# A change to a kernel

A Trainium2 kernel in raw Bass. Each change is traced through the code before it is run; then its result is given, and at the end why.

## The inputs

From the reference program:

~~~python
D_MODEL = 1024
BATCH = 1
SEQ = 512
DEPTH = 2
CHUNK = 64
MIX_WIDTH = D_MODEL
GMLP_WIDTH = MIX_WIDTH // 2
GMLP_GROUPS = 4
GMLP_GROUP_DIM = GMLP_WIDTH // GMLP_GROUPS
GMLP_BLOCK = 128
DIFF_WIDTH = MIX_WIDTH - GMLP_WIDTH
DIFF_HEADS = 4
DIFF_VDIM = DIFF_WIDTH // DIFF_HEADS
DIFF_QK_DIM = DIFF_VDIM // 2
ROPE_THETA = 10000.0
QBLK = 128
FFN_HIDDEN = int(math.ceil(8 * D_MODEL / 3 / 256)) * 256
Q_WIDTH = DIFF_HEADS * 2 * DIFF_QK_DIM
K_WIDTH = DIFF_HEADS * 2 * DIFF_QK_DIM
IN_WIDTH = 2 * GMLP_WIDTH + Q_WIDTH + K_WIDTH + DIFF_WIDTH
NORM_EPS = 1e-6
NEG_INF = -1e30
kernel_name = "hybrid_gmlp_diffattn_sandwich"
_drawn_inputs = setup_inputs
def setup_inputs(seed: int = 0) -> dict:
    key = jax.random.key(seed)
    ks = jax.random.split(key, 24)
    f32 = jnp.float32
    nrm = lambda k, shape, scale: jax.random.normal(k, shape, f32) * scale
    gain = lambda k, shape: 1.0 + 0.05 * jax.random.normal(k, shape, f32)
    return {
        "x": jax.random.normal(ks[0], (BATCH, SEQ, D_MODEL), f32),
        "pre_mix_g": gain(ks[1], (DEPTH, D_MODEL)),
        "w_in": nrm(ks[2], (DEPTH, D_MODEL, IN_WIDTH), D_MODEL ** -0.5),
        "gmlp_ln_g": gain(ks[3], (DEPTH, GMLP_WIDTH)),
        "gmlp_ln_b": nrm(ks[4], (DEPTH, GMLP_WIDTH), 0.02),
        "gmlp_ws": nrm(ks[5], (DEPTH, GMLP_GROUPS, GMLP_BLOCK, GMLP_BLOCK), GMLP_BLOCK ** -0.5),
        "gmlp_b": gain(ks[6], (DEPTH, GMLP_GROUPS, GMLP_BLOCK)),
        "lambda_q1": nrm(ks[7], (DEPTH, DIFF_QK_DIM), 0.1),
        "lambda_k1": nrm(ks[8], (DEPTH, DIFF_QK_DIM), 0.1),
        "lambda_q2": nrm(ks[9], (DEPTH, DIFF_QK_DIM), 0.1),
        "lambda_k2": nrm(ks[10], (DEPTH, DIFF_QK_DIM), 0.1),
        "subln_g": gain(ks[11], (DEPTH, DIFF_VDIM)),
        "w_out": nrm(ks[12], (DEPTH, MIX_WIDTH, D_MODEL), MIX_WIDTH ** -0.5),
        "post_mix_g": gain(ks[13], (DEPTH, D_MODEL)),
        "pre_ffn_g": gain(ks[14], (DEPTH, D_MODEL)),
        "w_gate_up": nrm(ks[15], (DEPTH, D_MODEL, 2 * FFN_HIDDEN), D_MODEL ** -0.5),
        "w_down": nrm(ks[16], (DEPTH, FFN_HIDDEN, D_MODEL), FFN_HIDDEN ** -0.5),
        "post_ffn_g": gain(ks[17], (DEPTH, D_MODEL)),
    }
def setup_inputs(seed=0):
    import zlib
    import numpy as np
    out = dict(_drawn_inputs(seed))
    spreads = {}
    factors = {'gmlp_ln_b': 5.784, 'lambda_q2': 3.848}
    for name, (base, spread) in spreads.items():
        noise = np.random.default_rng([zlib.crc32(name.encode()), seed]).standard_normal(out[name].shape)
        drawn = base * np.exp(spread * noise) if base else spread * noise
        out[name] = __import__('jax').numpy.asarray(drawn.astype(out[name].dtype))
    for name, factor in factors.items():
        out[name] = (out[name] * factor).astype(out[name].dtype)
    return out
~~~

## The kernel

This version passes the check below. Parts that the changes do not touch are left out, as marked.

~~~python
import math
from contextlib import ExitStack
import numpy as np
import concourse.bass as bass
from concourse import mybir
F32 = mybir.dt.float32
F32R = mybir.dt.float32r
BF16 = mybir.dt.bfloat16
ALU = mybir.AluOpType
ACT = mybir.ActivationFunctionType
AX_X = mybir.AxisListType.X
P = 128
EPS = 1e-6
NEG_INF = -1e30
def trunk(nc, x, pre_mix_g, w_in, gmlp_ln_g, gmlp_ln_b, gmlp_ws, gmlp_b, lambda_q1, lambda_k1, lambda_q2,
          lambda_k2, subln_g, w_out, post_mix_g, pre_ffn_g, w_gate_up, w_down, post_ffn_g, rope, out):
    L, D, IN = w_in.shape
    S = x.shape[1]
    FF = w_down.shape[1]
    KT = D // P
    ST = S // P
    G = gmlp_ws.shape[1]
    H = G
    HD = lambda_q1.shape[1]
    CH = 64
    FT = FF // P
    SCALE = HD ** -0.5
    NS = H * ST
    HALF = D // 2
    U0, V0, Q0, K0, A0 = 0, G * P, 2 * G * P, 3 * G * P, 4 * G * P
    assert L == 2 and (S, ST, KT, IN, FT) == (512, 4, 2 * G, 5 * G * P, 22) and 2 * HD == P
    C_VG, C_QK, C_VA, C_QK2, C_U, C_OUT, C_GU = 0, 2, 4, 6, 8, 10, 14
    C_DOWN = C_GU + FT
# ... lines 34 to 39 stand in the diff
    QK_BANKS = [4, 5, 6, 7, 0, 1, 0, 1]
    LN_G, LN_B, SUBLN, NPAR = 0, 4, 8, 9
    LAM_INIT = [0.8 - 0.6 * math.exp(-0.3 * l) for l in range(L)]
    ctx = ExitStack()
    with ctx:
        def sb(name, shape, dt=F32, stack=ctx):
# ... lines 46 to 52 stand in the diff
        w_hi = sb("w_hi", [P, 2, 2, CE], F32R)
        w_lo = sb("w_lo", [P, 2, 2, CE], F32R)
        with ExitStack() as mixers:
            v_gate = sb("v_gate", [P, ST, G * P], stack=mixers)
            v_att = sb("v_att", [P, ST, H * P], stack=mixers)
            swap = sb("swap", [P, 2, S], stack=mixers)
            scratch = sb("scratch", [P, 2, D], stack=mixers)
            attnT = sb("attnT", [P, 2048], stack=mixers)
            k_rot = sb("k_rot", [P, H, S], stack=mixers)
            uT = sb("uT", [P, G, S], stack=mixers)
            o_rows = sb("o_rows", [P, ST, H * P], stack=mixers)
            ws = sb("ws", [P, G, P], stack=mixers)
            trig = sb("trig", [P, 2, S], stack=mixers)
            ya_hi = sb("ya_hi", [P, G, S], F32R, mixers)
            wsT = sb("wsT", [P, G, P], stack=mixers)
            g_bias = sb("g_bias", [P, G, P], stack=mixers)
            add_t = sb("add_t", [P, G, P], stack=mixers)
            q_rot = sb("q_rot", [P, H, S], stack=mixers)
            ya_lo = sb("ya_lo", [P, G, S], F32R, mixers)
# ... lines 72 to 79 stand in the diff
        par = sb("par", [P, L, NPAR + 1])
        neg_lam = sb("neg_lam", [P, L])
# ... lines 82 to 107 left out
        par_rows = o_rows[:, 0, 0:P]
        lam_in = o_rows[:, 1, 0:4 * L * HD].rearrange("p (v l d) -> p v l d", v=4, l=L)
        lam_prod = o_rows[:, 2, 0:2 * L * HD].rearrange("p (v l d) -> p v l d", v=2, l=L)
# ... lines 111 to 122 stand in the diff
        gain0_spread = sem("gain0_spread")
        gpost_landed = sem("gpost_landed")
# ... lines 125 to 136 left out
        w_hi_ready = sem("w_hi_ready")
        w_ready = sem("w_ready")
        w_done = sem("w_done")
# ... lines 140 to 142 left out
        xn_ready = sem("xn_ready")
        xn_turned = sem("xn_turned")
        xg_hi_ready = sem("xg_hi_ready")
        xg_ready = sem("xg_ready")
# ... lines 147 to 155 left out
        x_ready = sem("x_ready")
# ... lines 157 to 195 left out
        gm_ready = sem("gm_ready")
        gm_added = sem("gm_added")
# ... lines 198 to 222 stand in the diff
            return t.rearrange("p (k c) -> p k c", k=KT)
        def wide(t):
# ... lines 225 to 229 left out
        def col_half(r):
            return slice(r * P, (r + 1) * P)
        block = ctx.enter_context(nc.Block())
        def weights_of(l, c, h):
# ... lines 234 to 238 left out
            if c < C_U:
                col, head = QK_TILES[2 * (c - C_QK if c < C_VA else c - C_QK2 + 2) + h]
                return tall, w_in_v[l, :, :, col + head * P:col + (head + 1) * P]
            if c < C_OUT:
                col = U0 + (2 * (c - C_U) + h) * P
                return tall, w_in_v[l, :, :, col:col + P]
            if c < C_GU:
                half, part = divmod(c - C_OUT, 2)
                k = 4 * part + 2 * h
                return wide, w_out_v[l, :, k:k + 2, half * HALF:(half + 1) * HALF]
            if c < C_DOWN:
                col = (c - C_GU) * P + h * FF
                return tall, w_gu_v[l, :, :, col:col + P]
            half, k = divmod(4 * (c - C_DOWN) + 2 * h, FT)
            return wide, w_dn_v[l, :, k:k + 2, half * HALF:(half + 1) * HALF]
        @block.sync
        def _(sp):
            x_view = x[0].rearrange("(r p) d -> r p d", p=P)
# ... lines 257 to 263 stand in the diff
                for h in range(2):
                    load_half(l, c, h)
            def load_gain(dst, src, landed):
                sp.dma_start(dst, src.partition_broadcast(P)).then_inc(landed, 16)
            def load_tables(l):
                sp.dma_start(trig[:, :, :], rope.rearrange("t p s -> p t s")).then_inc(tables_landed, 16)
                sp.dma_start(ws[:, :, :], gmlp_ws[l].rearrange("g t s -> t g s")).then_inc(tables_landed, 16)
                sp.dma_start(g_bias[:, :, :], gmlp_b[l].partition_broadcast(P)).then_inc(tables_landed, 16)
            def load_x(r):
                sp.dma_start(x_rows[:, r, :], x_view[r]).then_inc(x_landed[r], 16)
# ... lines 274 to 287 left out
            for n, v in enumerate((lambda_q1, lambda_q2, lambda_k1, lambda_k2)):
                sp.dma_start(lam_in[:, n, :, :], v.partition_broadcast(P)).then_inc(lam_landed, 16)
            for l in range(L):
# ... lines 291 to 293 left out
                else:
                    load(l, 0)
                    load(l, 1)
                    load(l, 2)
                    sp.wait_ge(w_done, upto(l - 1, LAST, 1))
                    load_tables(l)
                load(l, 3)
                load(l, 4)
# ... lines 302 to 314 stand in the diff
                d = slice(half * HALF, (half + 1) * HALF)
                sp.wait_ge(x_ready, 8 * (2 * L - 1) + n + 1)
                sp.dma_start(out[0, r * P:(r + 1) * P, d], x_rows[:, r, d]).then_inc(out_stored, 16)
            sp.wait_ge(out_stored, 16 * 2 * ST)
        @block.gpsimd
        def _(pool):
            tt = nc.gpsimd.tensor_tensor
# ... lines 322 to 325 left out
            def low(l, c, h):
                hi, lo = high_low(l, c, h)
                pool.wait_ge(w_hi_ready, upto(l, c, h))
                for piece in (slice(0, CE // 2), slice(CE // 2, CE)):
                    last = tt(lo[:, piece], raw_half(l, c, h)[:, piece], hi[:, piece].bitcast(F32), ALU.subtract)
                last.then_inc(w_ready, 1)
            def gated(l, g):
                pool.wait_ge(gm_added, G * l + g + 1)
                pool.wait_ge(u_gelu, G * l + g + 1)
                u = uT[:, g, :].rearrange("p (n t) -> p n t", n=ST)
                tt(u, u, v_gate[:, :, g * P:(g + 1) * P], ALU.mult).then_inc(ya_mul, 1)
# ... lines 337 to 342 stand in the diff
                        low(l, c, h)
                gated(l, 0)
                gated(l, 1)
                low(l, C_OUT + 1, 0)
# ... lines 347 to 349 left out
                gated(l, 3)
# ... lines 351 to 357 stand in the diff
        def _(pe):
            mm, tr = nc.tensor.matmul, nc.tensor.transpose
            def product(o, stat, mov, first, last):
                mm(o, stat[0], mov[0], start=first, stop=False)
                mm(o, stat[1], mov[0], start=False, stop=False)
                return mm(o, stat[0], mov[1], start=False, stop=last)
            def turn_rows(group, r):
                for half in range(2):
                    pe.wait_ge(xn_ready, 8 * group + 2 * r + half + 1)
                    for k in range(4):
                        at = half * HALF + k * P
# ... lines 369 to 375 stand in the diff
                                   (xg_hi[:, k, cols], xg_lo[:, k, cols]), k == 0, k == KT - 1)
                return last
# ... lines 378 to 384 stand in the diff
                return last
            def value_rows(l, c, c0, rows, into, row_ready, row_done, halves=range(2)):
                for h in halves:
                    k0 = 4 * (c - c0) + 2 * h
                    for r in rows:
# ... lines 390 to 394 left out
                        if rows[-1] == ST - 1 and r == ST - 1:
                            last.then_inc(w_done, 1)
# ... lines 397 to 457 left out
            def qk_half(l, n, ks):
# ... lines 459 to 467 left out
                if ks[-1] == KT - 1:
                    last.then_inc(w_done, 1)
            def u_half(l, t, ks):
# ... lines 471 to 476 left out
                if ks[-1] == KT - 1:
                    last.then_inc(w_done, 1)
            def y_left(r):
                cols = col_half(r)
                return lambda k: ((ya_hi[:, k, cols], ya_lo[:, k, cols]) if k < G else
                                  (xg_hi[:, k, cols], xg_lo[:, k, cols]))
            def out_k(l, k):
# ... lines 484 to 488 left out
                for r in (2, 3, 0, 1) if k == 0 else range(ST):
                    if k == 0 and r == 2:
# ... lines 491 to 497 stand in the diff
                        last.then_inc(w_done, 1)
                    elif k == KT - 1:
                        last.then_inc(y_a_done, 1)
# ... lines 501 to 507 stand in the diff
                        last.then_inc(w_done, 1)
                    elif k == KT - 1:
                        last.then_inc(y_b_done, 1)
# ... lines 511 to 521 stand in the diff
                half, k = divmod(4 * (c - C_DOWN) + 2 * h, FT)
                last = wide_part(l, c, h, 4 * half + r, hid_left(r), range(k, k + 2), 0, FT - 1)
                if r == last_row:
                    last.then_inc(w_done, 1)
                elif k + 2 == FT:
                    last.then_inc(y_b_done if half else y_a_done, 1)
# ... lines 528 to 541 left out
            for l in range(L):
                group = 2 * l
                def gate_row_ready(c, r):
                    pe.wait_ge(xg_ready, 8 * group + 2 * r + c - C_VG + 1)
# ... lines 546 to 666 left out
                for k in range(5, KT):
                    out_k(l, k)
                group = 2 * l + 1
                for r in range(2):
# ... lines 671 to 698 stand in the diff
                    down_rows(l, r)
                if l < L - 1:
# ... lines 701 to 706 left out
        def _(act):
            fn = nc.scalar.activation
            act.dma_start(gpre_row, pre_mix_g[0:1, :]).then_inc(gain0_landed, 16)
            def high(l, c, h):
                n = NC * l + c
                act.wait_ge(raw_landed[n % 2][h], 16 * (n // 2 + 1))
                if home[l, c] is None:
                    if c == C_GU:
# ... lines 715 to 722 stand in the diff
                    high(l, c, h)
            def root_of_row(group, r):
                fn(junk[:, :], x_rows[:, r, :], ACT.Square, accum_out=ssq_x[:, r:r + 1]).then_inc(ssq_x_ready, 1)
                act.wait_ge(ssq_x_ready, ST * group + r + 1)
                fn(root_x[:, r:r + 1], ssq_x[:, r:r + 1], ACT.Sqrt, scale=1.0 / D, bias=eps[:, :])\
                    .then_inc(root_x_ready, 1)
            def xg_high(group, r, halves=range(2)):
                for half in halves:
                    act.wait_ge(xn_turned, 8 * group + 2 * r + half + 1)
                    fn(xg_hi[:, 4 * half:4 * half + 4, col_half(r)], b_tr[4 * half + r][:, :, :], ACT.Copy)\
                        .then_inc(xg_hi_ready, 1)
            def square_a(b, l, r):
                if r < ST - 1:
                    act.wait_ge(y_a_done, 3 * b + r + 1)
                else:
                    act.wait_ge(w_done, upto(l, C_OUT + 1, 1) if b % 2 == 0 else upto(l, C_DOWN + 5, 0))
                if r >= 2:
                    act.wait_ge(ssq_a_ready, ST * b + r - 1)
                fn(junk[:, r % 2 * HALF:(r % 2 + 1) * HALF], bank[r][:, :], ACT.Square, accum_out=ssq_a[:, r:r + 1]).then_inc(ssq_a_ready, 1)
            def root_of_branch(b, l, r):
                if r < ST - 1:
                    act.wait_ge(y_b_done, 3 * b + r + 1)
                else:
                    act.wait_ge(w_done, upto(l, C_OUT + 3, 1) if b % 2 == 0 else upto(l, LAST, 1))
                if r == 0:
                    act.wait_ge(ssq_a_ready, ST * (b + 1))
                fn(junk[:, 0:HALF], bank[4 + r][:, :], ACT.Square, accum_out=ssq_b[:, r:r + 1])\
                    .then_inc(ssq_b_ready, 1)
                if r == 0:
                    act.wait_ge(bias_a_ready, b + 1)
# ... lines 753 to 758 stand in the diff
                    if r == 2:
                        xg_high(group, 0)
                    if r == ST - 1:
                        both_high(*second)
# ... lines 763 to 765 left out
                    act.wait_ge(x_ready, 8 * b + 2 * r + 2)
# ... lines 767 to 787 left out
            for l in range(L):
                def gate_gelu(r):
                    if r < ST - 1:
                        act.wait_ge(vg_done, 3 * l + r + 1)
                    else:
                        act.wait_ge(w_done, upto(l, C_VG + 1, 1))
                    if r == 0:
                        act.wait_ge(w_done, upto(l, C_VG, 1))
                    fn(v_gate[:, r, :], bank[r][:, :], ACT.Gelu).then_inc(vg_gelu, 1)
# ... lines 797 to 955 left out
                both_high(l, 13)
# ... lines 957 to 974 stand in the diff
                        for r in range(ST):
# ... lines 976 to 982 left out
        def _(dve):
            tt, ts, stt, copy = (nc.vector.tensor_tensor, nc.vector.tensor_scalar, nc.vector.scalar_tensor_tensor,
# ... lines 985 to 987 left out
            def norm_row(group, r):
# ... lines 989 to 991 left out
                for half in range(2):
                    d = slice(half * HALF, (half + 1) * HALF)
                    if group == 0:
                        dve.wait_ge(gain0_spread, half + 1)
                    stt(xn[:, r % 2, d], x_rows[:, r, d], rs_x[:, r:r + 1],
                        gpre[:, d] if group else bank[3 + 4 * half][:, :], ALU.mult, ALU.mult)\
                        .then_inc(xn_ready, 1)
            def xg_low(group, r):
                for half in range(2):
                    t = slice(4 * half, 4 * half + 4)
                    dve.wait_ge(xg_hi_ready, 8 * group + 2 * r + half + 1)
                    tt(xg_lo[:, t, col_half(r)], b_tr[4 * half + r][:, :, :], xg_hi[:, t, col_half(r)].bitcast(F32),
                       ALU.subtract).then_inc(xg_ready, 1)
            def gain_a(b):
                dve.wait_ge(gpost_landed, 16 * (b + 1))
                for r in range(ST):
                    dve.wait_ge(ssq_a_ready, ST * b + r + 1)
                    tt(bank[r][:, :], bank[r][:, :], gpost[:, 0:HALF], ALU.mult).then_inc(y_a_gained, 1)
                ts(bias_a[:, :], ssq_a[:, :], 1.0 / D, EPS, ALU.mult, ALU.add).then_inc(bias_a_ready, 1)
            def residual(b, r):
                dve.wait_ge(ssq_b_ready, ST * b + r + 1)
                tt(bank[4 + r][:, :], bank[4 + r][:, :], gpost[:, HALF:D], ALU.mult).then_inc(y_b_gained, 1)
                dve.wait_ge(root_y_ready, ST * b + r + 1)
# ... lines 1015 to 1020 stand in the diff
                stt(x_rows[:, r, HALF:D], bank[4 + r][:, :], rs_y[:, r:r + 1], x_rows[:, r, HALF:D], ALU.mult, ALU.add)\
                    .then_inc(x_ready, 1)
# ... lines 1023 to 1045 left out
            tt(lam_prod, lam_in[:, 0:2, :, :], lam_in[:, 2:4, :, :], ALU.mult).then_inc(lam_steps, 1)
            dve.wait_ge(lam_steps, 1)
            nc.vector.tensor_reduce(lam_sum[:, :, :], lam_prod, AX_X, ALU.add).then_inc(lam_ready, 1)
            for l in range(L):
                def rotate(n):
                    col, h = QK_TILES[n]
# ... lines 1052 to 1189 left out
                scale_head(H - 1)
# ... lines 1191 to 1206 stand in the diff
                    gain_a(2 * l + 1)
                    for r in range(ST):
# ... lines 1209 to 1235 left out
~~~

## The check

Each version is built for the chip and then run in the instruction-level simulator with its race detector on. The run must end, and the outputs must be finite and agree with the reference within bounds. A version can fail by a data race, a semaphore race, a deadlock, NaN or inf, wrong values, a read of memory that it has not written, or a refusal by the build. The simulator fills memory that was never written with NaN and refuses most reads of bytes that still belong to an earlier tile. The race detector takes semaphore waits and drains, with what follows from them, as order. Queue order serves between TensorE's matmuls and transposes, except in the row-tile case below; on another engine it does not order a compute instruction's write after an earlier compute instruction's read, whatever the distance. It also counts as data races, when nothing orders them, two engines on one PSUM bank and 32-partition quadrant, reads included; two matmuls from different row tiles of one tiling mode into one bank and quadrant; and two Pool instructions in which different Q7 cores both read or both write the same 16 partitions, the cores being counted from each operand's start partition. A wait on an engine's compute instruction covers its earlier compute instructions. Most reads of SBUF or PSUM bytes last written under another tensor's name are refused, padding included.

## Change 1, to the kernel above

~~~diff
--- before.py
+++ after.py
@@ -34,6 +34,11 @@
     NC = C_DOWN + 2 * FT // 4
     CE = 1024
     LAST = NC - 1
+    F0 = 2
+    B11, T1, B21, T3, T4, T2, B22 = range(7)
+    SLOTS, SE = 8, 512
+    SETS = [(0, 4, 5), (1, 6, 7)]
+    T_BANKS = {T1: 2, T2: 3}
     SC_BANKS = [(2, 3), (4, 5)]
     T_BANK, O_BANK = 6, 7
     QK_TILES = [(K0, 0), (Q0, 0), (K0, 1), (Q0, 1), (K0, 2), (Q0, 2), (K0, 3), (Q0, 3)]
@@ -46,7 +51,11 @@
             return stack.enter_context(nc.sbuf_tensor(name, shape, dt))
         def sem(name):
             return ctx.enter_context(nc.semaphore(name))
-        x_rows = sb("x_rows", [P, ST, D])
+        with ExitStack() as rows:
+            x_rows = sb("x_rows", [P, ST, D], stack=rows)
+            gpost = sb("gpost", [P, D], stack=rows)
+            gpre = sb("gpre", [P, D], stack=rows)
+        s_part = sb("s_part", [P, 6, 4, 256], F32R)
         xg_hi = sb("xg_hi", [P, KT, S], F32R)
         xg_lo = sb("xg_lo", [P, KT, S], F32R)
         raw = sb("raw", [P, 2, 2, CE])
@@ -72,8 +81,7 @@
         hid_hi = sb("hid_hi", [P, FT, S], F32R)
         hid_lo = sb("hid_lo", [P, FT, S], F32R)
         silu_t = sb("silu_t", [P, 4, S])
-        gpost = sb("gpost", [P, D])
-        gpre = sb("gpre", [P, D])
+        m1 = sb("m1", [P, 256])
         junk = sb("junk", [P, D], BF16)
         ident = sb("ident", [P, P])
         ones = sb("ones", [P, P])
@@ -111,12 +119,25 @@
         lam_sum = o_rows[:, 3, 0:2 * L].rearrange("p (v l) -> p v l", v=2)
         lam_exp = o_rows[:, 3, 64:64 + 2 * L].rearrange("p (v l) -> p v l", v=2)
         lam_d = o_rows[:, 3, 128:128 + L]
+        x_kept = attnT.rearrange("p (r h q) -> p r h q", r=2, h=2)
+        s3_full = o_rows
+        c11_u = silu_t[:, 2, :]
+        u_sum = silu_t[:, 3, :]
+        left, right = slice(0, 256), slice(256, 512)
+        A_PARTS = {"A11": (xg_hi[:, 0:4, left], xg_lo[:, 0:4, left]),
+                   "A12": (xg_hi[:, 4:8, left], xg_lo[:, 4:8, left]),
+                   "A22": (xg_hi[:, 4:8, right], xg_lo[:, 4:8, right]),
+                   "S4": (xg_hi[:, 0:4, right], xg_lo[:, 0:4, right]),
+                   "S3": (s_part[:, 0, :, :], s_part[:, 1, :, :]),
+                   "S2": (s_part[:, 2, :, :], s_part[:, 3, :, :]),
+                   "S1": (s_part[:, 4, :, :], s_part[:, 5, :, :])}
         def attn_t(n, k):
             at = AT_AT[n % ST] + k * P
             return attnT[:, at:at + P]
         banks = ctx.enter_context(nc.psum_tensor("banks", [P, 8, 512], F32))
         bank = [banks[:, i, :] for i in range(8)]
         b_tr = [bank[i][:, :].rearrange("p (r q) -> p r q", r=ST) for i in range(8)]
+        x_spill = nc.dram_tensor("x_spill", [S, D], F32)
         x_landed = [sem(f"x_landed{r}") for r in range(ST)]
         raw_landed = [[sem(f"raw_landed{b}{h}") for h in range(2)] for b in range(2)]
         gain0_landed = sem("gain0_landed")
@@ -198,25 +219,85 @@
         ya_mul = sem("ya_mul")
         ya_hi_ready = sem("ya_hi_ready")
         ya_ready = sem("ya_ready")
+        x_spilled = sem("x_spilled")
+        x_back = sem("x_back")
+        x_summed = sem("x_summed")
+        s_added = sem("s_added")
+        s_hi_ready = sem("s_hi_ready")
+        s_ready = sem("s_ready")
+        s_low_ready = sem("s_low_ready")
+        t_added = sem("t_added")
+        t_ready = sem("t_ready")
+        m1_copied = sem("m1_copied")
+        c11_u_ready = sem("c11_u_ready")
+        u_ready = sem("u_ready")
+        c2_ready = sem("c2_ready")
+        c12_ready = sem("c12_ready")
         silu_done = sem("silu_done")
         prod_done = sem("prod_done")
         hid_hi_ready = sem("hid_hi_ready")
         hid_ready = sem("hid_ready")
-        def upto(l, c, h):
-            return 2 * (NC * l + c) + h + 1
-        home, before, taken = {}, {}, [None, None]
+        def blocks(c):
+            return C_GU + F0 <= c < C_DOWN
+        def count(l, c, i, n_blocks):
+            return sum(n_blocks if blocks(m) else 2 for m in range(NC)) * l + \
+                sum(n_blocks if blocks(m) else 2 for m in range(c)) + i + 1
+        def upto(l, c, i):
+            return count(l, c, i, 7)
+        def low_upto(l, c, i):
+            return count(l, c, i, 5)
+        def s_upto(l, j, name):
+            return 8 * l + 2 * ("S3", "S2", "S1", "S4").index(name) + j + 1
+        def s_hi_upto(l, j, name):
+            return 8 * l + 2 * ("S3", "S1", "S2", "S4").index(name) + j + 1
+        def s_full(j, name):
+            return {"S3": s3_full[:, j, :], "S2": bank[6 + j], "S1": bank[2 + j], "S4": x_kept[:, j, 1, :]}[name]
+        def hidden_bank(f):
+            return SETS[f % 2][1] if f >= F0 else 4 + f
+        LOW_OF = {B11: 0, B21: 1, T3: 2, T4: 3, B22: 4}
+        T_LOW_OF = {T1: 0, T2: 1}
+        NB = FT - F0
+        def t_upto(l, f, n, each):
+            return each * (NB * l + f - F0) + n + 1
+        home, before, ring, taken = {}, {}, {}, [[None] * 2, [None] * 2]
+        turn_of = 0
         for l in range(L):
+            slots = None
             for c in range(NC):
                 if c == C_GU or (l and c == C_VG):
                     home[l, c] = None
+                elif blocks(c):
+                    if slots is None:
+                        slots = [taken[s // 4][s % 4 // 2] for s in range(SLOTS)]
+                        first_slot = 4 * (turn_of % 2)
+                    for i in range(7):
+                        s = (first_slot + 7 * (c - C_GU - F0) + i) % SLOTS
+                        ring[l, c, i] = s, slots[s]
+                        slots[s] = upto(l, c, i)
+                    if c == C_DOWN - 1:
+                        taken = [[max(slots[4 * b + 2 * h:4 * b + 2 * h + 2]) for h in range(2)] for b in range(2)]
+                        turn_of += NB * 7 % SLOTS // 4
                 else:
-                    b = sum(1 for v in home.values() if v is not None) % 2
-                    home[l, c], before[l, c], taken[b] = b, taken[b], (l, c)
+                    b = turn_of % 2
+                    home[l, c], before[l, c] = b, taken[b]
+                    taken[b] = [upto(l, c, h) for h in range(2)]
+                    turn_of += 1
         def high_low(l, c, h):
             if home[l, c] is not None:
                 return w_hi[:, home[l, c], h, :], w_lo[:, home[l, c], h, :]
             f = 2 * h + (FT - 4 if c == C_GU else 0)
             return [t[:, f:f + 2, :].rearrange("p k s -> p (k s)") for t in (hid_hi, hid_lo)]
+        def factor(l, f, i):
+            s, _ = ring[l, C_GU + f, i]
+            return [t.rearrange("p b h (u c) -> p (b h u) c", u=2)[:, s, :] for t in (w_hi, w_lo)]
+        def block_raw(l, f, row, col):
+            return raw_half(l, C_GU + f, col)[:, row * SE:(row + 1) * SE]
+        def t_place(l, f, i):
+            if i == T3:
+                return block_raw(l, f, 0, 1)
+            if i == T4:
+                return block_raw(l, f, 1, 0)
+            return bank[T_BANKS[i]]
         def raw_half(l, c, h):
             return raw[:, (NC * l + c) % 2, h, :]
         def tall(t):
@@ -257,7 +338,8 @@
             def load_half(l, c, h):
                 n = NC * l + c
                 if n >= 2:
-                    sp.wait_ge(w_ready, upto(0, n - 2, h))
+                    m, d = divmod(n - 2, NC)
+                    sp.wait_ge(w_ready, low_upto(m, d, LOW_OF[B22 if h else T4] if blocks(d) else h))
                 view, src = weights_of(l, c, h)
                 sp.dma_start(view(raw_half(l, c, h)), src).then_inc(raw_landed[n % 2][h], 16)
             def load(l, c):
@@ -302,13 +384,20 @@
                 sp.wait_ge(xn_ready, 8 * (2 * l + 1))
                 load_gain(gpost[:, :], post_mix_g[l], gpost_landed)
                 load_gain(gpre[:, :], pre_ffn_g[l], gpre_landed)
-                for c in range(5, 20):
+                for c in range(5, C_GU + F0 + 1):
                     load(l, c)
-                sp.wait_ge(xn_ready, 8 * (2 * l + 2))
+                for r in range(ST):
+                    sp.wait_ge(x_ready, 16 * l + 2 * r + 2)
+                    sp.dma_start(x_spill[r * P:(r + 1) * P, :], x_rows[:, r, :]).then_inc(x_spilled, 16)
+                for c in range(C_GU + F0 + 1, C_DOWN + 2):
+                    load(l, c)
+                sp.wait_ge(w_done, upto(l, C_DOWN - 1, B22))
+                for r in range(ST):
+                    sp.dma_start(x_rows[:, r, :], x_spill[r * P:(r + 1) * P, :]).then_inc(x_back, 16)
                 load_gain(gpost[:, :], post_ffn_g[l], gpost_landed)
                 if l < L - 1:
                     load_gain(gpre[:, :], pre_mix_g[l + 1], gpre_landed)
-                for c in range(20, NC):
+                for c in range(C_DOWN + 2, NC):
                     load(l, c)
             for n in range(2 * ST):
                 r, half = divmod(n, 2)
@@ -337,6 +426,18 @@
             def gated_low(l, g):
                 pool.wait_ge(ya_hi_ready, G * l + g + 1)
                 tt(ya_lo[:, g, :], uT[:, g, :], ya_hi[:, g, :].bitcast(F32), ALU.subtract).then_inc(ya_ready, 1)
+            def factor_low(l, f, i):
+                hi, lo = factor(l, f, i)
+                full = {B11: block_raw(l, f, 0, 0), B21: block_raw(l, f, 1, 0),
+                        B22: block_raw(l, f, 1, 1)}.get(i) if i in (B11, B21, B22) else t_place(l, f, i)
+                pool.wait_ge(w_hi_ready, upto(l, C_GU + f, i))
+                tt(lo, full, hi.bitcast(F32), ALU.subtract).then_inc(w_ready, 1)
+            def s_low(l, j, name):
+                hi, lo = A_PARTS[name]
+                at = slice(j * P, (j + 1) * P)
+                pool.wait_ge(s_hi_ready, s_hi_upto(l, j, name))
+                tt(lo[:, :, at], s_full(j, name).rearrange("p (k q) -> p k q", k=4), hi[:, :, at].bitcast(F32),
+                   ALU.subtract).then_inc(s_low_ready, 1)
             for l in range(L):
                 for c in range(C_OUT + 1):
                     for h in range(2):
@@ -351,7 +452,30 @@
                 gated_low(l, 2)
                 gated_low(l, 3)
                 low(l, C_OUT + 1, 1)
-                for c in range(C_OUT + 2, NC):
+                for c in range(C_OUT + 2, C_GU + 1):
+                    for h in range(2):
+                        low(l, c, h)
+                for r in range(2):
+                    pool.wait_ge(xg_ready, 8 * (2 * l + 1) + 2 * r + 2)
+                    for half in range(2):
+                        t = slice(4 * half, 4 * half + 4)
+                        last = tt(x_kept[:, r, half, :].rearrange("p (k q) -> p k q", k=4),
+                                  xg_hi[:, t, col_half(r)].bitcast(F32), xg_lo[:, t, col_half(r)].bitcast(F32), ALU.add)
+                    last.then_inc(x_summed, 1)
+                for c in range(C_GU + 1, C_GU + F0):
+                    for h in range(2):
+                        low(l, c, h)
+                s_low(l, 0, "S3")
+                s_low(l, 1, "S3")
+                for i in (B11, B21, T3, T4):
+                    factor_low(l, F0, i)
+                s_low(l, 0, "S4")
+                s_low(l, 1, "S4")
+                factor_low(l, F0, B22)
+                for f in range(F0 + 1, FT):
+                    for i in (B11, B21, T3, T4, B22):
+                        factor_low(l, f, i)
+                for c in range(C_DOWN, NC):
                     for h in range(2):
                         low(l, c, h)
         @block.tensor
@@ -369,7 +493,7 @@
                         last = tr(b_tr[4 * half + r][:, k, :], xn[:, r % 2, at:at + P], ident[:, :])
                     last.then_inc(xn_turned, 1)
             def tall_part(l, c, h, o, ks, cols=slice(0, S)):
-                pe.wait_ge(w_ready, upto(l, c, h))
+                pe.wait_ge(w_ready, low_upto(l, c, h))
                 hi, lo = [tall(t) for t in high_low(l, c, h)]
                 for k in ks:
                     last = product(bank[o][:, cols], (hi[:, k, :], lo[:, k, :]),
@@ -378,7 +502,7 @@
             def tall_tile(l, c, h, o):
                 return tall_part(l, c, h, o, range(KT))
             def wide_part(l, c, h, o, left, ks, first, last_k):
-                pe.wait_ge(w_ready, upto(l, c, h))
+                pe.wait_ge(w_ready, low_upto(l, c, h))
                 hi, lo = [wide(t) for t in high_low(l, c, h)]
                 for u, k in enumerate(ks):
                     last = product(bank[o][:, :], left(k), (hi[:, u, :], lo[:, u, :]), k == first, k == last_k)
@@ -491,7 +615,7 @@
                         pe.wait_ge(a_ready, NS * l + 15)
                     if k == 0 and r < 2:
                         pe.wait_ge(u_copied, G * l + 3 + r)
-                    pe.wait_ge(w_ready, upto(l, c, h))
+                    pe.wait_ge(w_ready, low_upto(l, c, h))
                     hi, lo = [wide(t)[:, u, :] for t in high_low(l, c, h)]
                     last = product(bank[r][:, :], y_left(r)(k), (hi, lo), k == 0, k == KT - 1)
                     if u == 1 and r == ST - 1:
@@ -501,7 +625,7 @@
             def out_rows(l, r, between=lambda: None):
                 for k in range(KT):
                     c, h = C_OUT + 2 + k // 4, k % 4 // 2
-                    pe.wait_ge(w_ready, upto(l, c, h))
+                    pe.wait_ge(w_ready, low_upto(l, c, h))
                     hi, lo = [wide(t)[:, k % 2, :] for t in high_low(l, c, h)]
                     last = product(bank[4 + r][:, :], y_left(r)(k), (hi, lo), k == 0, k == KT - 1)
                     if r == ST - 1 and k % 2:
@@ -511,11 +635,38 @@
                     if k == 2:
                         between()
             def gate_up(l, f, j, cols=slice(0, S), last_cols=True):
-                if j == 0 and f >= 4:
-                    pe.wait_ge(hid_ready, FT * l + f - 3)
-                last = tall_part(l, C_GU + f, j, 4 * j + f % 4, range(KT), cols)
+                last = tall_part(l, C_GU + f, j, 4 * j + f, range(KT), cols)
                 if last_cols:
                     last.then_inc(w_done, 1)
+            def block_product(l, f, i, part, o, cols):
+                if i in LOW_OF:
+                    pe.wait_ge(w_ready, low_upto(l, C_GU + f, LOW_OF[i]))
+                else:
+                    pe.wait_ge(t_ready, t_upto(l, f, T_LOW_OF[i], 2))
+                hi, lo = [t.rearrange("p (k c) -> p k c", k=4) for t in factor(l, f, i)]
+                for k in range(4):
+                    last = product(bank[o][:, cols], (hi[:, k, :], lo[:, k, :]),
+                                   (A_PARTS[part][0][:, k, :], A_PARTS[part][1][:, k, :]), k == 0, k == 3)
+                last.then_inc(w_done, 1)
+            def gate_up_blocks(l, f):
+                b0, b1, b2 = SETS[f % 2]
+                pe.wait_ge(hid_ready, FT * l + f - 1)
+                block_product(l, f, B11, "A11", b0, right)
+                if f == F0:
+                    pe.wait_ge(s_ready, 4 * (l + 1))
+                block_product(l, f, T1, "S1", b1, right)
+                pe.wait_ge(m1_copied, t_upto(l, f, 0, 1))
+                block_product(l, f, B21, "A12", b0, left)
+                if f == F0:
+                    pe.wait_ge(s_low_ready, 4 * l + 2)
+                block_product(l, f, T3, "S3", b1, left)
+                if f == F0:
+                    pe.wait_ge(hid_ready, FT * l + F0)
+                block_product(l, f, T4, "A22", b2, right)
+                block_product(l, f, T2, "S2", b0, right)
+                if f == F0:
+                    pe.wait_ge(s_low_ready, 4 * l + 4)
+                block_product(l, f, B22, "S4", b2, left)
             def hid_left(r):
                 return lambda k: (hid_hi[:, k, col_half(r)], hid_lo[:, k, col_half(r)])
             def down_part(l, c, h, r, last_row=ST - 1):
@@ -671,28 +822,28 @@
                     out_rows(l, r)
                 out_rows(l, 2, lambda: turn_rows(group, 0))
                 out_rows(l, 3, lambda: turn_rows(group, 1))
-                left_cols, right_cols = slice(0, S // 2), slice(S // 2, S)
                 pe.wait_ge(xg_ready, 8 * group + 4)
-                gate_up(l, 0, 0, left_cols, False)
+                gate_up(l, 0, 0, left, False)
                 turn_rows(group, 2)
-                gate_up(l, 0, 1, left_cols, False)
-                gate_up(l, 1, 0, left_cols, False)
+                gate_up(l, 0, 1, left, False)
+                gate_up(l, 1, 0, left, False)
                 turn_rows(group, 3)
-                gate_up(l, 1, 1, left_cols, False)
+                gate_up(l, 1, 1, left, False)
                 pe.wait_ge(xg_ready, 8 * group + 8)
-                for f in range(2):
-                    gate_up(l, f, 0, right_cols)
-                    gate_up(l, f, 1, right_cols)
-                for f in range(2, FT):
-                    gate_up(l, f, 0)
-                    gate_up(l, f, 1)
+                for f in range(F0):
+                    gate_up(l, f, 0, right)
+                    gate_up(l, f, 1, right)
+                for f in range(F0, FT):
+                    gate_up_blocks(l, f)
                 for c in range(C_DOWN, LAST - 1):
                     for h in range(2):
                         half, k = divmod(4 * (c - C_DOWN) + 2 * h, FT)
                         rows = (2, 3, 0, 1) if k == 0 and half == 0 else (0, 1, 2, 3)
                         for r in rows:
-                            if c == C_DOWN and h == 0:
-                                pe.wait_ge(hid_ready, FT * l + FT - 3 + (r + 2) % 4)
+                            if c == C_DOWN and h == 0 and r < 2:
+                                pe.wait_ge(c11_u_ready, t_upto(l, FT - 2 + r, 0, 1))
+                            elif half == 0 and k == FT - 2:
+                                pe.wait_ge(hid_ready, FT * (l + 1))
                             down_part(l, c, h, r, rows[-1])
                 group = 2 * l + 2
                 for r in range(2):
@@ -715,8 +866,8 @@
                         act.wait_ge(sc_ready, NS * (l + 1))
                     else:
                         act.wait_ge(w_done, upto(l - 1, C_DOWN + 6, 0))
-                elif before[l, c] is not None:
-                    act.wait_ge(w_done, upto(*before[l, c], h))
+                elif before[l, c][h] is not None:
+                    act.wait_ge(w_done, before[l, c][h])
                 fn(high_low(l, c, h)[0], raw_half(l, c, h), ACT.Copy).then_inc(w_hi_ready, 1)
             def both_high(l, c):
                 for h in range(2):
@@ -753,6 +904,20 @@
                 act.wait_ge(ssq_b_ready, ST * b + r + 1)
                 fn(root_y[:, r:r + 1], ssq_b[:, r:r + 1], ACT.Sqrt, scale=1.0 / D, bias=bias_a[:, r:r + 1])\
                     .then_inc(root_y_ready, 1)
+            def s_high(l, j, name):
+                act.wait_ge(s_added, s_upto(l, j, "S4" if name == "S2" else name))
+                fn(A_PARTS[name][0][:, :, j * P:(j + 1) * P], s_full(j, name).rearrange("p (k q) -> p k q", k=4),
+                   ACT.Copy).then_inc(s_hi_ready, 1)
+            def factor_high(l, f, i):
+                n = NC * l + C_GU + f
+                if i in (B11, B21, B22):
+                    act.wait_ge(raw_landed[n % 2][i == B22], 16 * (n // 2 + 1))
+                    full = block_raw(l, f, int(i != B11), int(i == B22))
+                else:
+                    act.wait_ge(t_added, t_upto(l, f, {T1: 0, T3: 1, T2: 3, T4: 3}[i], 4))
+                    full = t_place(l, f, i)
+                act.wait_ge(w_done, ring[l, C_GU + f, i][1])
+                fn(factor(l, f, i)[0], full, ACT.Copy).then_inc(w_hi_ready, 1)
             def boundary(b, l, first, second):
                 group = b + 1
                 for r in range(ST):
@@ -957,18 +1122,62 @@
                 for r in range(ST):
                     square_a(2 * l, l, r)
                 boundary(2 * l, l, (l, C_GU), (l, C_GU + 1))
-                def hidden(f):
-                    o = f % 4
+                def silu(f):
                     act.wait_ge(w_done, upto(l, C_GU + f, 0))
-                    fn(silu_t[:, o, :], bank[o][:, :], ACT.Silu).then_inc(silu_done, 1)
+                    fn(silu_t[:, f % 2, :], bank[f][:, :], ACT.Silu).then_inc(silu_done, 1)
+                def copy_m1(f):
+                    act.wait_ge(w_done, upto(l, C_GU + f, B11))
+                    fn(m1[:, :], bank[SETS[f % 2][0]][:, right], ACT.Copy).then_inc(m1_copied, 1)
+                def silu_11(f):
+                    act.wait_ge(c11_u_ready, t_upto(l, f, 0, 1))
+                    fn(silu_t[:, f % 2, left], c11_u[:, left], ACT.Silu)
+                def silu_21(f):
+                    act.wait_ge(c2_ready, t_upto(l, f, 0, 1))
+                    fn(silu_t[:, f % 2, right], bank[SETS[f % 2][2]][:, right], ACT.Silu).then_inc(silu_done, 1)
+                def hidden_high(f):
                     act.wait_ge(prod_done, FT * l + f + 1)
-                    fn(hid_hi[:, f, :], bank[4 + o][:, :], ACT.Copy).then_inc(hid_hi_ready, 1)
-                both_high(l, C_GU + 2)
-                hidden(0)
-                hidden(1)
-                for f in range(2, FT):
-                    both_high(l, C_GU + 1 + f)
-                    hidden(f)
+                    fn(hid_hi[:, f, :], bank[hidden_bank(f)][:, :], ACT.Copy).then_inc(hid_hi_ready, 1)
+                act.wait_ge(x_spilled, 16 * ST * (l + 1))
+                for name in ("S3", "S1", "S2"):
+                    for j in range(2):
+                        s_high(l, j, name)
+                factor_high(l, F0, B11)
+                silu(0)
+                factor_high(l, F0, T1)
+                factor_high(l, F0, B21)
+                hidden_high(0)
+                silu(1)
+                factor_high(l, F0, T3)
+                factor_high(l, F0, T4)
+                factor_high(l, F0, T2)
+                hidden_high(1)
+                act.wait_ge(w_done, upto(l, C_GU + F0 - 1, 1))
+                s_high(l, 0, "S4")
+                s_high(l, 1, "S4")
+                factor_high(l, F0, B22)
+                for f in range(F0, FT):
+                    later = f + 1 < FT
+                    if later:
+                        factor_high(l, f + 1, B11)
+                    else:
+                        both_high(l, C_DOWN)
+                    if f > F0:
+                        silu_11(f - 1)
+                        silu_21(f - 1)
+                    copy_m1(f)
+                    if later:
+                        factor_high(l, f + 1, T1)
+                    if f > F0:
+                        hidden_high(f - 1)
+                    if later:
+                        factor_high(l, f + 1, B21)
+                        factor_high(l, f + 1, T3)
+                        factor_high(l, f + 1, T4)
+                        factor_high(l, f + 1, T2)
+                        factor_high(l, f + 1, B22)
+                silu_11(FT - 1)
+                silu_21(FT - 1)
+                hidden_high(FT - 1)
                 for c in range(C_DOWN + 1, NC):
                     both_high(l, c)
                     if c == C_DOWN + 6:
@@ -1015,6 +1224,8 @@
                 nc.vector.reciprocal(rs_y[:, r:r + 1], root_y[:, r:r + 1]).then_inc(rs_y_ready, 1)
                 dve.wait_ge(rs_y_ready, ST * b + r + 1)
                 dve.wait_ge(y_a_gained, ST * b + r + 1)
+                if b % 2 and r == 0:
+                    dve.wait_ge(x_back, 16 * ST * (b // 2 + 1))
                 stt(x_rows[:, r, 0:HALF], bank[r][:, :], rs_y[:, r:r + 1], x_rows[:, r, 0:HALF], ALU.mult, ALU.add)\
                     .then_inc(x_ready, 1)
                 dve.wait_ge(y_b_gained, ST * b + r + 1)
@@ -1191,16 +1402,122 @@
                 for h in range(H):
                     head_low(h)
                 boundary(2 * l)
+                def s_sum(j, name):
+                    a11, a12 = x_kept[:, j, 0, :], x_kept[:, j, 1, :]
+                    a21, a22 = bank[2 + j][:, :], bank[6 + j][:, :]
+                    s2 = s_full(j, "S2")
+                    if name == "S3":
+                        one, other, op = a11, a21, ALU.subtract
+                    elif name == "S2":
+                        dve.wait_ge(s_added, s_upto(l, j, "S3"))
+                        one, other, op = a22, s_full(j, "S3"), ALU.subtract
+                    else:
+                        dve.wait_ge(s_added, s_upto(l, j, "S2"))
+                        one, other, op = (s2, a11, ALU.add) if name == "S1" else (a12, s2, ALU.subtract)
+                    tt(s_full(j, name), one, other, op).then_inc(s_added, 1)
+                def s_low(j, name):
+                    hi, lo = A_PARTS[name]
+                    at = slice(j * P, (j + 1) * P)
+                    dve.wait_ge(s_hi_ready, s_hi_upto(l, j, name))
+                    tt(lo[:, :, at], s_full(j, name).rearrange("p (k q) -> p k q", k=4), hi[:, :, at].bitcast(F32),
+                       ALU.subtract).then_inc(s_ready, 1)
+                def t_sum(f, i):
+                    b12, b22 = block_raw(l, f, 0, 1), block_raw(l, f, 1, 1)
+                    if i == T1:
+                        n = NC * l + C_GU + f
+                        for h in range(2):
+                            dve.wait_ge(raw_landed[n % 2][h], 16 * (n // 2 + 1))
+                        if f == F0:
+                            dve.wait_ge(s_ready, 4 * (l + 1))
+                        else:
+                            dve.wait_ge(t_ready, t_upto(l, f - 1, 0, 2))
+                        tt(t_place(l, f, T1), b12, block_raw(l, f, 0, 0), ALU.subtract).then_inc(t_added, 1)
+                    elif i == T3:
+                        dve.wait_ge(t_added, t_upto(l, f, 0, 4))
+                        tt(t_place(l, f, T3), b22, b12, ALU.subtract).then_inc(t_added, 1)
+                    elif i == T2:
+                        if f > F0:
+                            dve.wait_ge(t_ready, t_upto(l, f - 1, 1, 2))
+                        tt(t_place(l, f, T2), b22, t_place(l, f, T1), ALU.subtract).then_inc(t_added, 1)
+                    else:
+                        dve.wait_ge(t_added, t_upto(l, f, 2, 4))
+                        dve.wait_ge(w_ready, low_upto(l, C_GU + f, LOW_OF[B21]))
+                        tt(t_place(l, f, T4), block_raw(l, f, 1, 0), t_place(l, f, T2), ALU.subtract)\
+                            .then_inc(t_added, 1)
+                def t_low(f, i):
+                    hi, lo = factor(l, f, i)
+                    dve.wait_ge(w_hi_ready, upto(l, C_GU + f, i))
+                    tt(lo, t_place(l, f, i), hi.bitcast(F32), ALU.subtract).then_inc(t_ready, 1)
+                def sums_of_u(f):
+                    b0, b1, _ = SETS[f % 2]
+                    dve.wait_ge(m1_copied, t_upto(l, f, 0, 1))
+                    dve.wait_ge(w_done, upto(l, C_GU + f, T2))
+                    if f > F0:
+                        dve.wait_ge(silu_done, FT * l + f)
+                        dve.wait_ge(c2_ready, t_upto(l, f - 1, 0, 1))
+                    tt(c11_u.rearrange("p (a q) -> p a q", a=2), bank[b0].rearrange("p (a q) -> p a q", a=2),
+                       m1[:, :].unsqueeze(1).to_broadcast([P, 2, 256]), ALU.add).then_inc(c11_u_ready, 1)
+                    dve.wait_ge(c11_u_ready, t_upto(l, f, 0, 1))
+                    tt(u_sum.rearrange("p (a q) -> p a q", a=2), bank[b1].rearrange("p (a q) -> p a q", a=2),
+                       c11_u[:, right].unsqueeze(1).to_broadcast([P, 2, 256]), ALU.add).then_inc(u_ready, 1)
+                def outer_blocks(f):
+                    _, b1, b2 = SETS[f % 2]
+                    dve.wait_ge(u_ready, t_upto(l, f, 0, 1))
+                    dve.wait_ge(w_done, upto(l, C_GU + f, B22))
+                    tt(bank[b1][:, left], bank[b2][:, left], u_sum[:, right], ALU.add).then_inc(c12_ready, 1)
+                    o = banks[:, b1:b2 + 1:b2 - b1, right]
+                    tt(o, o, u_sum[:, left].unsqueeze(1).to_broadcast([P, 2, 256]), ALU.add).then_inc(c2_ready, 1)
                 def hidden(f):
-                    o = f % 4
+                    up = bank[hidden_bank(f)]
+                    if f < F0:
+                        dve.wait_ge(w_done, upto(l, C_GU + f, 1))
+                    else:
+                        dve.wait_ge(c12_ready, t_upto(l, f, 0, 1))
+                        dve.wait_ge(c2_ready, t_upto(l, f, 0, 1))
                     dve.wait_ge(silu_done, FT * l + f + 1)
-                    dve.wait_ge(w_done, upto(l, C_GU + f, 1))
-                    tt(bank[4 + o][:, :], bank[4 + o][:, :], silu_t[:, o, :], ALU.mult).then_inc(prod_done, 1)
+                    tt(up[:, :], up[:, :], silu_t[:, f % 2, :], ALU.mult).then_inc(prod_done, 1)
+                def hidden_low(f):
                     dve.wait_ge(hid_hi_ready, FT * l + f + 1)
-                    tt(hid_lo[:, f, :], bank[4 + o][:, :], hid_hi[:, f, :].bitcast(F32), ALU.subtract)\
+                    tt(hid_lo[:, f, :], bank[hidden_bank(f)][:, :], hid_hi[:, f, :].bitcast(F32), ALU.subtract)\
                         .then_inc(hid_ready, 1)
-                for f in range(FT):
-                    hidden(f)
+                dve.wait_ge(x_summed, 2 * (l + 1))
+                for name in ("S3", "S2", "S1", "S4"):
+                    for j in range(2):
+                        s_sum(j, name)
+                for name in ("S1", "S2"):
+                    for j in range(2):
+                        s_low(j, name)
+                t_sum(F0, T1)
+                t_sum(F0, T3)
+                hidden(0)
+                hidden_low(0)
+                t_low(F0, T1)
+                t_sum(F0, T2)
+                t_sum(F0, T4)
+                t_low(F0, T2)
+                hidden(1)
+                hidden_low(1)
+                for f in range(F0, FT):
+                    later = f + 1 < FT
+                    if f > F0:
+                        outer_blocks(f - 1)
+                    if later:
+                        t_sum(f + 1, T1)
+                    if f > F0:
+                        hidden(f - 1)
+                    if later:
+                        t_sum(f + 1, T3)
+                    if f > F0:
+                        hidden_low(f - 1)
+                    if later:
+                        t_low(f + 1, T1)
+                        t_sum(f + 1, T2)
+                        t_sum(f + 1, T4)
+                        t_low(f + 1, T2)
+                    sums_of_u(f)
+                outer_blocks(FT - 1)
+                hidden(FT - 1)
+                hidden_low(FT - 1)
                 if l < L - 1:
                     boundary(2 * l + 1)
                 else:
~~~

### Trace

1. The hunks, in diff order.
- Constants add F0=2, seven block names, eight 512-element slots, SETS (0,4,5)/(1,6,7) and T banks 2 and 3.
- `x_rows`, `gpost` and `gpre` move to a closed stack, and `s_part` follows it. `m1` is new.
- Views are added on attnT, o_rows and silu_t, along with `x_spill` and new semaphores.
- Counting and homes: `upto` (7 per block tile), `low_upto` (5), `ring`, `taken`, `before`, `factor`, `block_raw`.
- SP: raw-reuse waits, spill and restore of x_rows, later gain loads.
- Pool: `factor_low`, `s_low`, the sum into x_kept.
- PE: `gate_up_blocks`, and new waits before down.
- ACT: the wait on `before`, `s_high`, `factor_high`, a rewritten hidden loop.
- DVE: the x_back wait, S and T sums, U sums, outer blocks, hidden.

2. Overlay sizes. x_rows is 16384 B, gpost 4096 and gpre 4096, 24576 in all. s_part is 6*4*256*4 = 24576. Net growth is m1, 1024 B; lines 82 to 107 are left out, so no total can be formed. ACT waits `x_spilled` for 16*4*(l+1) and then s_added, which follows the DVE reads of gpost and gpre. The overlay is ordered. SP restores after the last B22 product, and DVE waits x_back 64 at b=1 and 128 at b=3.

3. Is the algebra right? S3=A11-A21, S2=A22-S3, S1=S2+A11, S4=A12-S2. T1=B12-B11, T3=B22-B12, T2=B22-T1, T4=B21-T2 (sign flipped). c11_u left is M(B21)+m1 and right is M(T2)+m1. u_sum adds bank b1. The C12 half takes bank b2 left plus u_sum right, and the right halves of b1 and b2 add u_sum left. With T4 negated, C21 takes a plus sign, as coded. The values agree.

4. Do starts in a shared bank spoil data? T2 starts on b0 right after m1 is copied, and B21 starts on b0 left. The Trainium skill's PSUM page says that a first matmul clears bits over the bank, not data. Every earlier group there has ended, so its sums remain.

5. PSUM sharing. S1 lies in banks 2 and 3, S2 in 6 and 7. `s_high` of S2 waits for S4's sum, so ACT and DVE do not read bank 6+j together. T1 in bank 2 is read by ACT under t_added. DVE reaches T2's sum only after `t_low(T1)` has waited w_hi_ready. Bank 3 is read by ACT only after the T4 sum. PE enters banks 0 and 4 at f=2 after hid_ready 1, and bank 5 after hid_ready 2. These close.

6. Raw reuse. Half 0 waits for T4's low and half 1 for B22's low. T3 replaces B12 after T1 has been added. T4 replaces B21 after pool's low of B21 (`LOW_OF[B21]`). Every reader is covered.

7. Slot homes, layer 0. c=0..13 take turns 0..13. c=14 has home None. c=15 takes turn 14, so b=0 and turn_of becomes 15. At c=16 `first_slot = 4 * (turn_of % 2)` = 4. Tile f, product i uses slot (4+7(f-2)+i)%8.
- f=2: slots 4,5,6,7,0,1,2.
- f=3: slots 3,4,5,6,7,0,1. B11 takes slot 3, last held by c=13, and T1 takes slot 4, last held by f=2's B11.
- f=21: 4+133=137, which is 1 mod 8, so slots 1,2,3,4,5,6,7 for B11,T1,B21,T3,T4,T2,B22. Slot 0 still holds f=20's B22.

8. A middle trip, f=10. ACT's first line for f+1, B11, waits for f=9's B22. `copy_m1(10)` waits only for B11 of 10. T1(11) then waits for B11(10), B21(11) for T1(10), and T3(11) for B21(10). That last one comes after m1 has been copied, so PE can supply it. DVE's order outer, T1, hidden, T3, hidden_low, t_low, T2, T4, t_low, sums meets these in turn. No cycle in steady state.

9. The end of the ring. At c=35, `taken = [[max(slots[4 * b + 2 * h:4 * b + 2 * h + 2]) ...` gives taken[0][0] = max(f=20 B22, f=21 B11) = upto(0,35,B11), and taken[0][1] = max(slot 2, slot 3) = upto(0,35,B21). Then `turn_of += NB * 7 % SLOTS // 4` adds 140%8//4 = 1, so turn_of is 16 and C_DOWN gets b=0. Hence `before[0, 36]` = [upto(0,35,B11), upto(0,35,B21)].

10. Question: can ACT meet that wait? In the trip f=21, `later` is false, and ACT's first action is `both_high(l, C_DOWN)`. Half 0 waits for w_done through B11 of f=21. PE reaches that, since its `hid_ready` wait, FT*l+20, is met by hidden(19) in trip 20. Half 1 runs `act.wait_ge(w_done, before[l, c][h])` and needs the B21 product of f=21.

11. PE for f=21 issues B11, then T1 into bank 6, then stops at `pe.wait_ge(m1_copied, t_upto(l, f, 0, 1))`, value 20 in layer 0. Increments of m1_copied come only from `copy_m1`, which gave 19 for f=2..20. `copy_m1(21)` stands after `both_high(l, C_DOWN)`, `silu_11(20)` and `silu_21(20)` in ACT's stream. So ACT waits for B21's w_done while PE waits for the copy that ACT has not issued. No other engine increments m1_copied, and w_done is raised only by PE. The count cannot be reached by surplus, because each product adds one in PE's order and PE is stopped at T1.

12. Could the parity differ and avoid it? Turn 15 is fixed by the printed loop and the asserted FT of 22. C_DOWN is the next holder of slots 0 to 3, and slot 3 is B21's. The hang already stands in layer 0.

13. Remaining places. The waits before down, c11_u_ready for banks 0 and 1 and hid_ready at k=20, are consistent, but the run would not get there.

14. Weighing. Values, bank sharing and the overlay close in the printed lines. The cycle between ACT's half 1 of C_DOWN and PE's B21 of f=21 holds on every schedule, with no earlier fault found. The forecast is a deadlock in the first layer's last block tile.

Verdict before the run: it deadlocks (chance of passing: 3 in 100).

### Result

The version deadlocked.

~~~text
DeadlockException: Deadlock detected!
simulate(): machine quiescent with 27 timeline(s) still parked — deadlock:
  core 0 I-12324: parked on SemWait { wait: SyncWait { sync_type: semaphore, id: 201, ant_name: Some("silu_done"), wait_mode: sem_ge_imm, wait_value: Some(21), wait_reg: None }, receive_overhead_ns: 7 }
  core 0 I-229: parked on SemWait { wait: SyncWait { sync_type: semaphore, id: 125, ant_name: Some("w_done"), wait_mode: sem_ge_imm, wait_value: Some(172), wait_reg: None }, receive_overhead_ns: 0 }
[cut]
~~~

## Trying a fix

Step 11 found this fault: `hidden(20)` waits for `silu_done` 21 from `silu_21(20)`, stuck behind `both_high(l, C_DOWN)`; SP waits for `w_done` 172, B22 of f=21. The cut message shows neither ACT's nor PE's wait. Moving `both_high` after `copy_m1(21)` breaks the cycle.

~~~diff
--- before.py
+++ after.py
@@ -1160,6 +1160,4 @@
                     if later:
                         factor_high(l, f + 1, B11)
-                    else:
-                        both_high(l, C_DOWN)
                     if f > F0:
                         silu_11(f - 1)
@@ -1176,4 +1174,6 @@
                         factor_high(l, f + 1, T2)
                         factor_high(l, f + 1, B22)
+                    else:
+                        both_high(l, C_DOWN)
                 silu_11(FT - 1)
                 silu_21(FT - 1)
~~~

`copy_m1(21)` now precedes the wait for B21 of f=21, so PE can supply it; PE needs no later ACT step for B21. Both halves still follow every block conversion and precede C_DOWN+1, so the counts of `w_hi_ready` stay and no space is added. The risk is a fault hidden behind the hang: the down products, the restore of `x_rows`, or a left-out wait in layer 1. The printed waits there close. Chance of passing: 85 in 100.

The patched version passed the check.

The pass confirms that layer 0's last block tile now drains, and that the down products, the restore of `x_rows` and layer 1 hold in the simulator; the patched version was not run on a chip. The patch cures the fault: no wait is dropped. It gives up converting `C_DOWN` ahead of `silu_11(20)`, `silu_21(20)`, `copy_m1(21)` and `hidden_high(20)`. Only half 1 is in the cycle: half 0 waits for B11 of f=21, which PE reaches without a later ACT step, so its conversion could have stayed where it was.

## Why change 1 failed

The rule: an engine that runs in order must not wait for a product that needs one of its own later instructions. `before[0, 36][1]` is 32 + 133 + 3 = 168, and B11 and T1 bring PE only to 167. Before the change, buffers alternated by whole tiles, so C_DOWN's wait named tile 34, which needed nothing that ACT had yet to issue. By the code's cyclic waits a chip would hang as well.

The trace in hindsight. The forecast of a deadlock was right, by the right cause. Step 11 decided it, resting on the arithmetic of step 9.

False in step 7: "B11 takes slot 3, last held by c=13". Turn 13 is odd and fills slots 4 to 7; slot 3 was held by c=15, half 1 (turn 14, b=0). The conclusion does not use it.

False in step 10: the wait "is met by hidden(19)". `hid_ready` 20 comes from `hidden_low(19)`, still in trip 20.

The failing run did not reach the values or the PE waits before down, which step 13 called consistent; the patched version passed through both. Step 2's space total rested on left-out lines and was rightly left open.

To carry over. When weight slots change hands, compute for each conversion which product it must wait for, and check that everything this product needs from the waiting engine stands earlier in that engine's stream, above all in the last trip, where a ring is handed back to whole tiles.
